# A change to a kernel

A Trainium2 kernel in Tile for eight cores. Each change is traced through the code before it is run; then its result is given, and at the end why.

## The inputs

From the reference program:

~~~python
D_MODEL = 1024
BATCH = 1
SEQ = 256
DEPTH = 2
GRID_W = 64
CTX_LEN = 256
HEAD_DIM = 64
NA_HEADS = 8
NA_WIDTH = NA_HEADS * HEAD_DIM
NA_WIN_ROWS = 8
NA_WIN_COLS = 16
NA_QBLOCK_COLS = 16
NA_KBLOCK_COLS = 2 * NA_WIN_COLS
LRU_WIDTH = D_MODEL // 2
LRU_BLOCKS = 8
LRU_BLOCK = LRU_WIDTH // LRU_BLOCKS
LRU_CONV_W = 4
LRU_C = 8.0
MIX_WIDTH = NA_WIDTH + LRU_WIDTH
MIX_IN_WIDTH = 3 * NA_WIDTH + 2 * LRU_WIDTH
FNET_GROUPS = 4
N_EXPERTS = 16
N_EXPERT_GROUPS = 4
EXPERTS_PER_GROUP = N_EXPERTS // N_EXPERT_GROUPS
TOP_K = 2
D_FF_EXPERT = 512
N_EVEN_LAYERS = (DEPTH + 1) // 2
N_ODD_LAYERS = DEPTH // 2
RMS_EPS = 1e-6
MASK_VALUE = -1e30
kernel_name = "hybrid_na_rglru_fnet_grouped_moe"
~~~

The reference program's inputs, by name, type and shape, before any split over the cores:

~~~text
x: bfloat16 [1, 256, 1024]
c: bfloat16 [1, 1024]
ctx: bfloat16 [1, 256, 1024]
c_ctx: bfloat16 [1024]
ada_w: bfloat16 [2, 1024, 6144]
ada_b: bfloat16 [2, 6144]
norm_mix: bfloat16 [2, 1024]
norm_ffn: bfloat16 [2, 1024]
mix_w_in: bfloat16 [1, 1024, 2560]
mix_w_out: bfloat16 [1, 1024, 1024]
na_q_norm: bfloat16 [1, 64]
na_k_norm: bfloat16 [1, 64]
na_rpb: bfloat16 [1, 8, 15, 31]
lru_conv_w: bfloat16 [1, 4, 512]
lru_conv_b: bfloat16 [1, 512]
lru_gate_r_w: bfloat16 [1, 2, 8, 64, 64]
lru_gate_r_b: bfloat16 [1, 2, 512]
lru_gate_i_w: bfloat16 [1, 2, 8, 64, 64]
lru_gate_i_b: bfloat16 [1, 2, 512]
lru_lambda: bfloat16 [1, 2, 512]
fnet_w_out: bfloat16 [1, 1024, 1024]
router_w: bfloat16 [1024, 16]
router_bias: bfloat16 [16]
moe_w_gate: bfloat16 [2, 16, 1024, 512]
moe_w_up: bfloat16 [2, 16, 1024, 512]
moe_w_down: bfloat16 [2, 16, 512, 1024]
~~~

## The kernel

This version passes the check below. Parts that the changes do not touch are left out, as marked.

~~~python
import contextlib
import ml_dtypes
import numpy as np
import concourse.bass as bass
from concourse import mybir
BF = mybir.dt.bfloat16
ET = mybir.EngineType
I32 = mybir.dt.int32
CAP = -1
F32 = mybir.dt.float32
AF = mybir.ActivationFunctionType
ALU = mybir.AluOpType
AX = mybir.AxisListType
ALL = ("core_a", "core_b", "hbm")
GROUPS = [list(range(8))]
EPS = 1e-6
MASK = -1e30
def input_shard_spec():
    return {
        "c": (None, ALL),
        "c_ctx": (ALL,),
        "ada_w": (None, ALL, None),
# ... lines 23 to 35 left out
def _consts():
    n = np.arange(256)
    ang = 2.0 * np.pi * ((n[:, None] * n[None, :]) % 256) / 256.0
    dft = np.stack([np.cos(ang) / 16.0, np.sin(ang) / 16.0, -np.sin(ang) / 16.0])
    dft = dft.reshape(3, 2, 128, 256).transpose(2, 0, 1, 3).astype(ml_dtypes.bfloat16)
    ident = np.eye(128, dtype=np.float32)
# ... lines 42 to 45 left out
    m = np.tile(np.where(ok, 0.0, MASK), (2, 4))
# ... lines 47 to 49 left out
def kernel(tc, ins, outs):
# ... lines 51 to 55 left out
    V, S, G, T, Y = nc.vector, nc.scalar, nc.gpsimd, nc.tensor, nc.sync
    def exchange(pairs, **pat):
        with tc.collective(replica_groups=GROUPS, shared_outs=[d for d, _ in pairs], sems=len(pairs)) as cc:
            ns = [cc.remote_dma_broadcast_einops(d, s, remote_sem=r, **pat) for (d, s), r in zip(pairs, cc.sems)]
            for (d, _), r, n in zip(pairs, cc.sems, ns):
                cc.wait_inc(r, n, acquire=[d])
    with tc.sbuf_pool(name="sb", bufs=1) as sb, tc.psum_pool(name="ps", bufs=1) as ps, tc.manual_schedule():
        def tl(name, shape, dt=BF, **kw):
            return sb.tile(shape, dt, name=name, **kw)
        def pt(name, shape, tag, dt=F32, bufs=1):
            return ps.tile(shape, dt, name=name, tag=tag, bufs=bufs)
# ... lines 67 to 69 left out
        S.dma_start(out=cs_raw[:, 0:1], in_=ins["c"].rearrange("o p -> p o"))
        S.dma_start(out=cs_raw[:, 1:2], in_=ins["c_ctx"].rearrange("(p o) -> p o", o=1))
        S.preload_act_table_set("natural_log_exp_and_others")
        ada = [tl("ada0", [128, 6144], tag="ada")]
        Y.dma_start(out=ada[0][:, 0:2048], in_=ins["ada_w"][0, :, 0:2048])
        xin = tl("xin", [128, 4, 1024], tag="xin")
        win = tl("win", [128, 8, 5, 64], tag="win")
        wsrc = ins["mix_w_in"][0].rearrange("(k p) (c h e) -> p k c h e", p=128, c=5, h=8)
        def load_x(i, nm):
            Y.dma_start(out=xin[:, 2 * i:2 * i + 2, :], in_=ins[nm][0].rearrange("(t p) d -> p t d", p=128))
        def load_win(c):
            sc = (0, 1, 3, 2, 4)[c]
            Y.dma_start(out=win[:, :, c, :], in_=wsrc[:, :, sc, bass.ds(pid, 1), :])
# ... lines 83 to 90 left out
        ident, flip, maskt = cm[:, 0:128], cm[:, 128:256], cm[:, 256:512]
# ... lines 92 to 95 left out
        G.dma_start(out=ident, in_=cm_d[:, 0:128])
        G.dma_start(out=aux_r[0:96, :], in_=ins["ada_b"].rearrange("l (q p) -> (l q) p", p=128))
        G.dma_start(out=aux_r[96:112, :], in_=ins["norm_mix"].rearrange("l (q p) -> (l q) p", p=128))
        G.dma_start(out=aux_r[112:128, :], in_=ins["norm_ffn"].rearrange("l (q p) -> (l q) p", p=128))
        G.dma_start(out=lrow[0:4], in_=bass.AP(ins["lru_conv_w"], 0, [[64, 4], [0, 2], [1, 64]]))
        G.dma_start(out=lrow[4:5], in_=bass.AP(ins["lru_conv_b"], 0, [[0, 1], [0, 2], [1, 64]]))
        G.dma_start(out=lrow[5:6], in_=bass.AP(ins["lru_gate_r_b"], 0, [[0, 1], [64, 2], [1, 64]]))
        G.dma_start(out=lrow[6:7], in_=bass.AP(ins["lru_gate_i_b"], 0, [[0, 1], [64, 2], [1, 64]]))
# ... lines 104 to 123 left out
        xo_r = tl("xo_r", [32, 1024], tag="xo_r")
# ... lines 125 to 127 left out
        wg, wu, wd = [], [], []
# ... lines 129 to 133 left out
        dft = tl("dft", [128, 3, 2, 256])
        iota1 = tl("iota1", [128, 1], F32)
        iotar = tl("iotar", [128, 1], I32)
        def load_gu(l):
            for e in range(2):
                for w, nm in ((wg, "moe_w_gate"), (wu, "moe_w_up")):
                    for k in range(8):
                        Y.dma_start(out=w[l][:, e, k], in_=ins[nm][l, e, k * 128:(k + 1) * 128, :])
        def load_d(l):
            for e in range(2):
                for k in range(4):
                    for a in range(2):
                        Y.dma_start(out=wd[l][:, e, k, 512 * a:512 * a + 512], in_=ins["moe_w_down"][l, e, k * 128:(k + 1) * 128, 512 * a:512 * a + 512])
        def load_fnet():
            for k in range(4):
                Y.dma_start(out=fw[:, 2 * k:2 * k + 2], in_=ins["fnet_w_out"][0, k * 256:(k + 1) * 256, :].rearrange("(k p) c -> p k c", p=128))
            for d in range(3):
                Y.dma_start(out=dft[:, d], in_=dft_d[:, d, :, :])
        def after_pool(t):
            G.memset(t, 0.0)
        ones = tl("ones", [128, 128])
        V.memset(ones[:], 1.0)
        wsink = tl("wsink", [128, 512])
        V.memset(wsink[:], 0.0)
        def warm(n, tile, N=256):
            for _ in range(n):
                T.matmul(tile, ones[:], wsink[:, 0:N], start=True, stop=True)
# ... lines 161 to 193 left out
        G.memset(win[0:1, 0, 3, 0:1], 0.0)
        cc1.wait_inc(cc1.sems[0], n1, acquire=[mr1[:]])
        open1.__exit__(None, None, None)
        late_loads()
# ... lines 198 to 200 left out
        xT = tl("xT", [128, 2, 8, 256], tag="xT")
        junk = tl("junk", [128, 2, 1024], tag="pnj")
        def tr_x(i, h):
            tp = pt("tp", [128, 4, 256], "c", BF, 2)
            for k in range(4):
                for t in range(2):
                    T.transpose(tp[:, k, t * 128:(t + 1) * 128], xin[:, 2 * i + t, (4 * h + k) * 128:(4 * h + k + 1) * 128], ident)
            return tp
        def stats(i):
            s2 = slice(2 * i, 2 * i + 2)
            S.activation(msx[:, s2], ssx[:, s2], AF.Ln, scale=1.0 / 1024, bias=epsb[:, 0:1])
            S.activation(rsx[:, s2], msx[:, s2], AF.Exp, scale=-0.5)
# ... lines 213 to 233 left out
        wL = tl("wL", [128, 8, 5, 64], tag="wL")
        wC = tl("wC", [128, 8, 3, 64])
        wlo = tl("wlo", [128, 8, 3, 64], tag="wlo")
        def abc(s, n):
            return A0[:, :, s:s + 1].broadcast_to([128, 8, n])
        def flat(a):
            return a.rearrange("p c e -> p (c e)")
# ... lines 241 to 301 left out
        def ctx_hi(t):
            for k in range(8):
                T.matmul(qp[2 + t][:, 64:256], xT[:, 1, k, t * 128:(t + 1) * 128], flat(wC[:, k]), start=(k == 0), stop=False)
        def ctx_lo(t):
            for k in range(8):
                T.matmul(qp[2 + t][:, 64:128], xT[:, 1, k, t * 128:(t + 1) * 128], wlo[:, k, 2], start=False, stop=(k == 7))
# ... lines 308 to 320 left out
        def conv_in(s):
            xbT[s] = pt(f"xbT{s}", [128, 256], "ec"[s], bufs=1 + s)
            for u in range(2):
                x = qx[:, (1 - s) * 2 + u, 128:192]
                T.transpose(xbT[s][0:64, u * 128:u * 128 + 128], x, identf[:])
                T.transpose(xbT[s][64:128, 128 - u * 128:256 - u * 128], x, identf[:, ::-1])
# ... lines 327 to 331 left out
        md2 = tl("md2", [128, 10, 8], F32)
        Am = tl("Am", [128, 3, 8], F32)
        def ada_mm(l, q0, nq):
            m2 = pt("m2", [128, 48, 2], "a")
            for q in range(nq):
                T.matmul(m2[:, q, :], ada[l][:, (q0 + q) * 128:(q0 + q + 1) * 128], cs[:, 0:4:2], start=True, stop=True)
            return m2
        def ada_sum(mr, nq, r0):
            dst = md2[:, r0:r0 + nq // 8, :].rearrange("p a b -> p (a b)")
            V.tensor_reduce(dst, mr[:].rearrange("p r f -> p f r"), AX.X, ALU.add)
            V.tensor_tensor(dst, dst, aux[:, 16 + r0 * 8:16 + r0 * 8 + nq], ALU.add)
        def am(i, q, g0):
            V.scalar_tensor_tensor(Am[:, i, :], md2[:, q, :], 1.0, aux[:, g0:g0 + 8], ALU.add, ALU.mult)
# ... lines 345 to 352 left out
        S.activation(ssf, ssf, AF.Ln, scale=1.0 / 64, bias=epsb[:, 0:1])
        S.activation(rsf, ssf, AF.Exp, scale=-0.5)
# ... lines 355 to 369 left out
        def dup(i, lo):
            return qx[:, 2 * i:2 * i + 2, lo:lo + 64].unsqueeze(2).broadcast_to([128, 2, 2, 64])
        def rbc(i, a):
            return rs[:, 2 * i:2 * i + 2, a:a + 1].unsqueeze(3).broadcast_to([128, 2, 2, 64])
# ... lines 374 to 399 left out
        KH = tl("KH", [128, 512])
        KL = tl("KL", [64, 512])
        QS = tl("QS", [128, 256])
# ... lines 403 to 418 left out
        PT = tl("PT", [128, 4, 2, 128])
# ... lines 420 to 441 left out
        wz = pt("wz", [128, 512], "c", bufs=2)
# ... lines 443 to 460 left out
        for k in range(8):
            T.transpose(xop[:, k, :], xo_r[:, k * 128:(k + 1) * 128], ident[0:32, 0:32])
        xres = tl("xres", [128, 8, 32], F32)
        mixs = tl("mixs", [128, 256])
        op = pt("op", [64, 256], "e")
        for kk in range(4):
            T.matmul(op[:], vb[:, kk, :], PT[:, kk].rearrange("p t q -> p (t q)"), start=(kk == 0), stop=(kk == 3))
        wz = pt("wz", [128, 512], "a")
        warm(5, wz[:], 512)
        S.copy(mixs[0:64, :], op[:])
        S.copy(xres[:], xop[:])
        yy = tl("yy", [64, 256], F32)
        V.tensor_tensor(yy[:], hh[0:64, 256:512], hh[64:128, 511:255:-1], ALU.add)
        V.tensor_tensor(mixs[64:128, :], yy[:], gel[:], ALU.mult)
        Bm = (1, 4, 7)
        G.iota(iotar[:], pattern=[[0, 1]], base=1, channel_multiplier=1)
        G.tensor_copy(iota1[:], iotar[:])
        rwf = tl("rwf", [128, 8, 16], F32)
        G.tensor_copy(rwf[:], rw[:])
        sq = tl("sq", [128, 8, 32])
        pieces = ((0, 4), (4, 6), (6, 8))
        def part(t, a, b):
            return t[:, 256 * a:256 * b].rearrange("p (s m t) -> p s m t", s=8, t=32)
        def pair(t, mp):
            a, b = [p for p in pieces if p[0] <= 2 * mp < p[1]][0]
            return part(t, a, b)[:, :, 2 * mp - a:2 * mp - a + 2, :].rearrange("p s m t -> p m s t")
        def evict_blocks(produce, yb, tags="bb"):
            for mp in range(4):
                yp = pt("yp", [128, 2, 256], tags[mp % 2], bufs=2)
                for j in range(2):
                    produce(2 * mp + j, yp[:, j, :])
                (S.copy if mp % 2 else V.tensor_copy)(pair(yb, mp), yp[:].rearrange("p m (s t) -> p m s t", s=8))
        def new_yb():
            return tl("yb", [128, 2048], tag="wL")
        def reduce_update(yb, gate, fill=None, busy=True, add=None):
            yr = tl("yr", [128, 2048], tag="yr")
            exchange([tuple(part(t, a, b).rearrange("p s m t -> p s (m t)") for t in (yr, yb)) for a, b in pieces], rearrange="R p S f -> S p R f")
            if fill:
                fill()
            zsb = pt("zsb", [128, 512], "c", bufs=2)
            warm(6 if busy else 4, zsb[:], 512)
            for a, b in pieces:
                n = b - a
                zs = pt("zs", [128, n, 32], "c", bufs=2)
                src = part(yr, a, b).rearrange("p s m t -> p s (m t)")
                for r in range(8):
                    T.matmul(zs[:].rearrange("p m t -> p (m t)"), ident, src[:, r], start=(r == 0), stop=(r == 7))
                tz = tl("tz", [128, n, 32], F32, tag="tz", bufs=2)
                V.tensor_tensor(tz[:], zs[:], gate[:, a:b].unsqueeze(2).broadcast_to([128, n, 32]), ALU.mult)
                if add:
                    add(a, b, tz[:], xres[:, a:b, :])
                else:
                    V.tensor_tensor(xres[:, a:b, :], tz[:], xres[:, a:b, :], ALU.add)
        def norm(l_i, warmups=6, split=True):
            xa = tl("xa", [128, 8, 32], F32, tag="xa")
            for a, c in pieces if split else ((0, 8),):
                b = slice(a, c)
                S.activation(sq[:, b, :], xres[:, b, :], AF.Square)
                V.tensor_tensor(xa[:, b], xres[:, b], Am[:, l_i, b].unsqueeze(2).broadcast_to([128, c - a, 32]), ALU.mult)
            sp_ = pt("sp_", [128, 256], "a")
            warm(warmups, sp_[:])
            for k in range(8):
                T.matmul(sp_[:, 0:32], ones[:], sq[:, k, :], start=(k == 0), stop=(k == 7))
            rt = tl("rt", [128, 32], F32, tag="rt")
            S.activation(rt[:], sp_[:, 0:32], AF.Ln, scale=1.0 / 1024, bias=epsb[:, 0:1])
            S.activation(rt[:], rt[:], AF.Exp, scale=-0.5)
            return xa, rt
        def finish_h(l_i, xa, rt, E=V):
            hl = tl("hl", [128, 2, 128], tag="hl", bufs=2)
            bm = md2[:, Bm[l_i], :].unsqueeze(2).broadcast_to([128, 8, 32])
            hx = tl("hx", [128, 8, 32], F32, tag="hx")
            for h in range(2):
                b = slice(4 * h, 4 * h + 4)
                E.tensor_tensor(hx[:, b], xa[:, b], rt[:].unsqueeze(1).broadcast_to([128, 4, 32]), ALU.mult)
                E.tensor_tensor(hl[:, h].rearrange("p (t k) -> p k t", k=4), hx[:, b], bm[:, b], ALU.add)
            return hl
        def send(cc, i, d, s, **pat):
            n = cc.remote_dma_broadcast_einops(d, s, remote_sem=cc.sems[i], **pat)
            cc.wait_inc(cc.sems[i], n, acquire=[d])
        def view(hall):
            return lambda k, t: hall[:, k // 4, slice(0, 8) if t is None else slice(4 * t, 4 * t + 4)].rearrange("p r (t k) -> p (r t) k", k=4)[:, :, k % 4]
        def router_bias_term(l_i):
            bmx = tl("bmx", [128, 8, 32], F32, tag="hx")
            G.tensor_copy(bmx[:], md2[:, Bm[l_i], :].unsqueeze(2).broadcast_to([128, 8, 32]))
            lp = pt("lpb", [32, 16], "a")
            for k in range(8):
                T.matmul(lp[:], bmx[:, k, :], rwf[:, k, :], start=(k == 0), stop=(k == 7))
            lb = tl("lb", [32, 16], F32, tag="lb")
            S.copy(lb[:], lp[:])
            return lb
        def rt_(name, shape, dt=F32):
            return tl("r_" + name, shape, dt, tag="r_" + name)
        def moe(l, fills=None, add=None):
            l_i = 2 * l
            xa, rt = norm(l_i, split=(l == 0))
            lp = pt("lp", [32, 16], "e")
            for k in range(8):
                T.matmul(lp[:], xa[:, k, :], rwf[:, k, :], start=(k == 0), stop=(k == 7))
            rj = rt_("j", [32, 32])
            rc = rt_("c", [32, 1])
            V.scalar_tensor_tensor(rj[:], rt[0:32, :], 1.0, identf[0:32, 0:32], ALU.mult, ALU.mult, accum_out=rc[:, 0:1])
            s_ = rt_("s", [32, 16])
            V.scalar_tensor_tensor(s_[:], lp[:], rc[:, 0:1], lbs[l][:], ALU.mult, ALU.add)
            S.activation(s_[:], s_[:], AF.Exp, scale=-1.0)
            hl = finish_h(l_i, xa, rt, G)
            S.preload_act_table(AF.Silu)
            if fills:
                fills[0]()
            else:
                wz = pt("wz", [128, 512], "c", bufs=2)
                warm(8, wz[:], 512)
            hall = tl("hall", [128, 2, 8, 128], tag="xT")
            gr = tl("gr", [32, 8, 2], tag="gr", bufs=2)
            mr = tl("mr", [32, 8, 1], F32, tag="mr", bufs=2)
            with tc.collective(replica_groups=GROUPS, shared_outs=[hall[:, 0], hall[:, 1], mr[:], gr[:]], sems=4) as cc:
                for h in range(2):
                    send(cc, h, hall[:, h], hl[:, h], repeat="R p f -> S p R f")
                V.tensor_scalar(s_[:], s_[:], 1.0, None, ALU.add)
                V.reciprocal(s_[:], s_[:])
                sel = rt_("sel", [32, 16])
                V.tensor_tensor(sel[:], s_[:], rb[:], ALU.add)
                s5 = sel[:].rearrange("p (q c) -> p q c", c=2)
                hi = rt_("hi", [32, 8])
                su = rt_("su", [32, 8])
                V.tensor_reduce(hi[:], s5, AX.X, ALU.max)
                V.tensor_reduce(su[:], s5, AX.X, ALU.add)
                hp = rt_("hp", [32, 4])
                sx = rt_("sx", [32, 4])
                V.tensor_reduce(hp[:], hi[:].rearrange("p (g c) -> p g c", c=2), AX.X, ALU.add)
                V.tensor_reduce(sx[:], su[:].rearrange("p (g c) -> p g c", c=2), AX.X, ALU.max)
                gs = rt_("gs", [32, 4])
                V.tensor_tensor(gs[:], hp[:], sx[:], ALU.max)
                gm = rt_("gm", [32, 1])
                V.tensor_reduce(gm[:], gs[:], AX.X, ALU.max)
                mk = rt_("mk", [32, 4])
                V.tensor_scalar(mk[:], gs[:], gm[:, 0:1], 1.0, ALU.is_ge, ALU.subtract)
                msel = rt_("msel", [32, 16])
                V.scalar_tensor_tensor(
                    msel[:].rearrange("p (g c) -> p g c", c=4), mk[:].unsqueeze(2).broadcast_to([32, 4, 4]), 1e30,
                    sel[:].rearrange("p (g c) -> p g c", c=4), ALU.mult, ALU.add)
                top = rt_("top", [32, 8])
                V.max(top[:], msel[:])
                h2 = rt_("h2", [32, 8])
                V.tensor_reduce(h2[:], msel[:].rearrange("p (q c) -> p q c", c=2), AX.X, ALU.max)
                m8 = rt_("m8", [32, 8, 1])
                V.tensor_scalar(m8[:, :, 0], h2[:], top[:, 1:2], None, ALU.is_ge)
                send(cc, 2, mr[:], m8[:], rearrange="R p S f -> S p R f")
                gt = rt_("gt", [32, 16])
                den = rt_("den", [32, 1])
                V.scalar_tensor_tensor(gt[:], msel[:], top[:, 1:2], s_[:], ALU.is_ge, ALU.mult, accum_out=den[:, 0:1])
                V.reciprocal(den[:], den[:])
                gb_ = rt_("gb", [32, 8, 2], BF)
                V.tensor_scalar(gb_[:].rearrange("p s e -> p (s e)"), gt[:], den[:, 0:1], None, ALU.mult)
                send(cc, 3, gr[:], gb_[:], rearrange="R p S f -> S p R f")
                after_pool(wd[l][0:1, 0, 0, 0:1])
                load_d(l)
                if l == 0:
                    load_gu(1)
            hk = view(hall)
            mb = tl("mb", [128, 4, 1024], tag="xin")
            htok = mb[:, 0:2]
            idb = ident[0:32, 0:32].unsqueeze(1).broadcast_to([32, 8, 32])
            exm = rt_("exm", [32, 8, 32], BF)
            V.tensor_tensor(exm[:], mr[:].broadcast_to([32, 8, 32]), idb, ALU.mult)
            tps = []
            for t in range(2):
                tp = pt("htp", [128, 8, 128], "c", BF, 2)
                for k in range(8):
                    T.transpose(tp[:, k, :], hk(k, t), ident)
                tps.append(tp)
            S.copy(htok[:, 1].rearrange("p (k d) -> p k d", k=8), tps[1][:])
            row = pt("row", [128, 256], "e")
            warm(2, row[:])
            T.matmul(row[:], ones[0:32, :], exm[:].rearrange("p r t -> p (r t)"), start=True, stop=True)
            if fills:
                fills[1]()
                exchange([(mrb[:], msb[:, 1])], repeat="R p f -> S p R f")
                fills[2]()
            else:
                wz = pt("wz", [128, 512], "c", bufs=2)
                warm(5, wz[:], 512)
            exg = rt_("exg", [32, 2, 8, 32], BF)
            for e in range(2):
                G.tensor_tensor(exg[:, e], gr[:, :, e].unsqueeze(2).broadcast_to([32, 8, 32]), idb, ALU.mult)
            cum = tl("cum", [128, 256], F32, tag="th0")
            V.tensor_tensor_scan(cum[:], onesf[:, 0:1].broadcast_to([128, 256]), row[:], 0.0, ALU.mult, ALU.add)
            cnt = tl("cnt", [1, 1], I32, tag="cnt", bufs=2)
            S.copy(cnt[:], cum[0:1, 255:256])
            slot = tl("slot", [128, 256], tag="slot")
            V.scalar_tensor_tensor(slot[:], cum[:], iota1[:, 0:1], row[:], ALU.is_equal, ALU.mult)
            V.tensor_copy(htok[:, 0].rearrange("p (k d) -> p k d", k=8), tps[0][:])
            stp = pt("stp", [128, 2, 128], "b", BF, 2)
            for t in range(2):
                T.transpose(stp[:, t, :], slot[:, 128 * t:128 * t + 128], ident)
            wz = pt("wz", [128, 512], "d", bufs=2)
            warm(2, wz[:], 512)
            tok = tl("tok", [128, 2, 128], tag="tok")
            S.copy(tok[:], stp[:])
            rv = nc.values_load(cnt[0:1, 0:1], engines=[ET.PE, ET.Activation, ET.DVE, ET.Pool, ET.SP],
                                skip_runtime_bounds_check_because="only compared, never used as an address")
            yb = new_yb()
            with tc.If(rv < CAP + 1) as cmp:
                sparse(l, mb, slot, tok, exg, yb)
            with cmp.Else():
                dense(l, hk, exg, yb, mb[:, 0:2])
            S.preload_act_table_set("natural_log_exp_and_others")
            if l == 0:
                wd.append(tl("wd1", [128, 2, 4, 1024], tag="wg0"))
            reduce_update(yb, md2[:, (3, 9)[l], :], None if l else fill0, add=add)
        def gate_rows(exg):
            grow = pt("grow", [128, 2, 256], "a")
            T.matmul(grow[:].rearrange("p e t -> p (e t)"), ones[0:32, :], exg[:].rearrange("p e r t -> p (e r t)"), start=True, stop=True)
            return grow
        def sparse(l, mb, slot, tok, exg, yb):
            htok = mb[:, 0:2]
            xg = mb[:, 2].rearrange("p (k s) -> p k s", k=8)
            for j in range(4):
                xp = pt("xgp", [128, 2, 128], "db"[j // 2], bufs=2)
                for k in range(2):
                    for t in range(2):
                        T.matmul(xp[:, k, :], htok[:, t, (2 * j + k) * 128:(2 * j + k + 1) * 128], tok[:, t, :], start=(t == 0), stop=(t == 1))
                if j % 2:
                    S.copy(xg[:, 2 * j:2 * j + 2, :], xp[:])
                else:
                    V.tensor_copy(xg[:, 2 * j:2 * j + 2, :], xp[:])
            act = tl("act_s", [128, 8, 128], tag="PT")
            aus = []
            gsl = rt_("gsl", [128, 2])
            gj = tl("gj", [128, 256], F32, tag="cum2")
            gd = tl("gd", [128, 2, 128], tag="gd")
            gw = None
            def gated(i):
                V.tensor_tensor(act[:, 2 * i:2 * i + 2, :], aus[i][:], gw[:, i // 2, :].unsqueeze(1).broadcast_to([128, 2, 128]), ALU.mult)
            for i in range(4):
                e, f0 = i // 2, 2 * (i % 2)
                gu = pt("gus", [128, 2, 2, 128], "c", bufs=2)
                for f in range(2):
                    for j, w in enumerate((wg[l], wu[l])):
                        for k in range(8):
                            T.matmul(gu[:, f, j, :], w[:, e, k, (f0 + f) * 128:(f0 + f + 1) * 128], xg[:, k, :], start=(k == 0), stop=(k == 7))
                sl = tl("sls", [128, 2, 128], F32, tag="sl", bufs=2)
                S.activation(sl[:], gu[:, :, 0, :], AF.Silu)
                au = tl(f"aus{i}", [128, 2, 128], F32, tag="aus", bufs=2)
                V.tensor_tensor(au[:], gu[:, :, 1, :], sl[:], ALU.mult)
                aus.append(au)
                if i == 0:
                    grow = gate_rows(exg)
                    for x in range(2):
                        V.scalar_tensor_tensor(gj[:], slot[:], 1.0, grow[:, x, :], ALU.mult, ALU.mult, accum_out=gsl[:, x:x + 1])
                    V.tensor_tensor(gd[:], ident.unsqueeze(1).broadcast_to([128, 2, 128]), gsl[:].unsqueeze(2).broadcast_to([128, 2, 128]), ALU.mult)
                elif i == 1:
                    gw = pt("gw", [128, 2, 128], "e")
                    T.matmul(gw[:].rearrange("p e s -> p (e s)"), ones[:], gd[:].rearrange("p e s -> p (e s)"), start=True, stop=True)
                    gated(0)
                    gated(1)
                else:
                    gated(i)
            ys = mb[:, 3]
            yq = [pt(f"ysp{q}", [128, 256], "dc"[q // 2], bufs=2) for q in range(4)]
            def down(q, e):
                for i in range(4 * e, 4 * e + 4):
                    T.matmul(yq[q][:], act[:, i, :], wd[l][:, e, i % 4, 256 * q:256 * q + 256], start=(i == 0), stop=(i == 7))
            def take(q):
                (S.copy if q % 2 else V.tensor_copy)(ys[:, 256 * q:256 * q + 256], yq[q][:])
            def scatter(q):
                yp = pt("yp", [128, 2, 256], "b", bufs=2)
                for j in range(2):
                    T.matmul(yp[:, j, :], ys[:, 256 * q + 128 * j:256 * q + 128 * j + 128], slot[:], start=True, stop=True)
                (V.tensor_copy if q in (1, 2) else S.copy)(pair(yb, q), yp[:].rearrange("p m (s t) -> p m s t", s=8))
            for q in range(4):
                down(q, 0)
            down(0, 1)
            take(0)
            down(1, 1)
            take(1)
            scatter(0)
            down(2, 1)
            take(2)
            scatter(1)
            down(3, 1)
            take(3)
            scatter(2)
            scatter(3)
        def dense(l, hk, exg, yb, tmp):
            gsr = tl("gsr", [128, 2, 256], tag="cum2")
            S.copy(gsr[:], gate_rows(exg)[:])
            act = tl("act", [128, 2, 4, 256], tag="qx")
            with tc.For_i(0, 2) as e:
                with tc.For_i(0, 4) as f:
                    gu = pt("gu", [128, 2, 256], "d", bufs=2)
                    for i, w in enumerate((wg[l], wu[l])):
                        for k in range(8):
                            wk = w[:, bass.ds(e, 1), k, bass.ds(f * 128, 128)].rearrange("p o f -> p (o f)")
                            T.matmul(gu[:, i, :], wk, hk(k, None), start=(k == 0), stop=(k == 7))
                    sl = tl("sl", [128, 256], F32, tag="sl", bufs=2)
                    S.activation(sl[:], gu[:, 0, :], AF.Silu)
                    au = tl("au", [128, 256], F32, tag="aus", bufs=2)
                    V.tensor_tensor(au[:], gu[:, 1, :], sl[:], ALU.mult)
                    ge = gsr[:, bass.ds(e, 1), :].rearrange("p o t -> p (o t)")
                    V.tensor_tensor(act[:, bass.ds(e, 1), bass.ds(f, 1), :].rearrange("p a o t -> p (a o t)"), au[:], ge, ALU.mult)
            tmp = tmp.rearrange("p a d -> p (a d)").rearrange("p (m t) -> p m t", t=256)
            with tc.For_i(0, 8) as m:
                yp = pt("ypd", [128, 256], "b", bufs=2)
                for i in range(8):
                    T.matmul(yp[:], wd[l][:, i // 4, i % 4, bass.ds(m * 128, 128)], act[:, i // 4, i % 4, :], start=(i == 0), stop=(i == 7))
                V.tensor_copy(tmp[:, bass.ds(m, 1), :].rearrange("p o t -> p (o t)"), yp[:])
            for q in range(4):
                V.tensor_copy(pair(yb, q), tmp[:, 2 * q:2 * q + 2, :].rearrange("p m (s t) -> p m s t", s=8))
        MM = tl("MM", [128, 8, 2, 128], tag="win")
        gf = tl("gf", [128, 1], F32)
        def spectrum(k0, k1):
            for k in range(k0, k1):
                g, at = k // 2, k % 2
                mp = pt("mp", [128, 2, 128], "d", bufs=2)
                for ci in range(2):
                    for bt in range(2):
                        T.matmul(mp[:, ci, :], dft[:, ci, bt, at * 128:at * 128 + 128], fw[:, g * 2 + bt, :], start=(bt == 0), stop=(bt == 1))
                S.copy(MM[:, k], mp[:])
        def fill0():
            ada_sum(mrb, 48, 4)
            am(1, 5, 104)
            am(2, 8, 120)
            V.tensor_copy(gf[:], md2[:, 6, bass.ds(pidv, 1)])
        S.preload_act_table_set("natural_log_exp_and_others")
        lbs = [router_bias_term(0)]
        yb = new_yb()
        evict_blocks(lambda m, o: T.matmul(o, wo[:, m * 128:(m + 1) * 128], mixs[:], start=True, stop=True), yb, "bd")
        reduce_update(yb, md2[:, 0, :], busy=False, fill=lambda: (after_pool(fw[0:1, 0, 0:1]), load_fnet()))
        mrb = None
        def fill_a():
            nonlocal m2b
            m2b = ada_mm(1, 0, 48)
            S.copy(msb[:, 0], m2b[:, 0:48, 0])
            wz = pt("wz", [128, 512], "c", bufs=2)
            warm(3, wz[:], 512)
            spectrum(0, 4)
        def fill_b():
            V.tensor_tensor(msb[:, 1], m2b[:, 0:48, 1], msb[:, 0], ALU.add)
            spectrum(4, 6)
        def fill_c():
            spectrum(6, 8)
        m2b = None
        msb = tl("msb", [128, 2, 48], F32)
        mrb = tl("mrb", [128, 8, 48], F32)
        moe(0, (fill_a, fill_b, fill_c))
        hl = finish_h(1, *norm(1))
        hall = tl("hall", [128, 2, 8, 128], tag="xT")
        exchange([(hall[:, h], hl[:, h]) for h in range(2)], repeat="R p f -> S p R f")
        wz = pt("wz", [128, 512], "c", bufs=2)
        warm(7, wz[:], 512)
        lbs.append(router_bias_term(2))
        hk = view(hall)
        U = tl("U", [128, 2, 256])
        for t in range(2):
            up = pt("up", [128, 256], "b", bufs=2)
            if t == 0:
                warm(4, up[:])
            for k in range(8):
                T.matmul(up[:], hk(k, t), MM[:, k].rearrange("p c n -> p (c n)"), start=(k == 0), stop=(k == 7))
            if t:
                S.copy(U[:, t, :], up[:])
            else:
                V.tensor_copy(U[:, t, :], up[:])
        fo = pt("fo", [128, 256], "e")
        n = 0
        for t in range(2):
            for ci, di in ((0, 0), (1, 2)):
                T.matmul(fo[:], U[:, t, ci * 128:(ci + 1) * 128], dft[:, di, t, :], start=(n == 0), stop=(n == 3))
                n += 1
        fs = tl("fs", [128, 8, 32], F32)
        V.tensor_scalar(fs[:].rearrange("p s t -> p (s t)"), fo[:], gf[:, 0:1], None, ALU.mult)
        fr = tl("fr", [128, 8, 32], F32)
        wz = pt("wz", [128, 512], "c", bufs=2)
        warm(5, wz[:], 512)
        exchange([(fr[:], fs[:])], rearrange="R p S f -> S p R f")
        V.tensor_tensor(xres[:], fr[:], xres[:], ALU.add)
        xo = tl("xo", [128, 8, 32])
        def add_out(a, b, z, x):
            V.tensor_tensor(xo[:, a:b], z, x, ALU.add)
        moe(1, add=add_out)
        xot = tl("xot", [32, 1024], tag="xo_r")
        for i, (a, b) in enumerate(pieces):
            tpo = pt("tpo", [32, (b - a) * 128], "eab"[i], BF, (1, 1, 2)[i])
            for k in range(a, b):
                T.transpose(tpo[:, (k - a) * 128:(k - a + 1) * 128], xo[:, k, :], ident)
            (V.tensor_copy if i == 1 else S.copy)(xot[:, 128 * a:128 * b], tpo[:])
        xall = tl("xall", [128, 8192], tag="wu0")
        alls = [xall[0:32, 1024 * a:1024 * b].rearrange("p (r d) -> p r d", r=8) for a, b in pieces]
        exchange([(d, xot[:, 128 * a:128 * b]) for d, (a, b) in zip(alls, pieces)], repeat="R p f -> S p R f")
        for i, (a, b) in enumerate(pieces):
            (S if i % 2 else Y).dma_start(out=out[0, :, 128 * a:128 * b].rearrange("(r p) d -> p r d", p=32), in_=alls[i])
~~~

## The check

Each version is built for the chip and then run in the instruction-level simulator with its race detector on. The run must end, and the outputs must be finite and agree with the reference within bounds. A version can fail by a data race, a semaphore race, a deadlock, NaN or inf, wrong values, a read of memory that it has not written, or a refusal by the build. The simulator fills memory that was never written with NaN and refuses most reads of bytes that still belong to an earlier tile. Tile gives a tile its slot at its first write; tiles of one tag take their slots in the order in which the code first writes them, while other ready work may be reordered; a deadlock over slots is found when the kernel is built. The race detector takes semaphore waits and drains, with what follows from them, as order. Queue order serves between TensorE's matmuls and transposes, except in the row-tile case below; on another engine it does not order a compute instruction's write after an earlier compute instruction's read, whatever the distance. It also counts as data races, when nothing orders them, two engines on one PSUM bank and 32-partition quadrant, reads included; two matmuls from different row tiles of one tiling mode into one bank and quadrant; and two Pool instructions in which different Q7 cores both read or both write the same 16 partitions, the cores being counted from each operand's start partition. A wait on an engine's compute instruction covers its earlier compute instructions. Most reads of SBUF or PSUM bytes last written under another tensor's name are refused, padding included.

## Change 1, to the kernel above

~~~diff
--- before.py
+++ after.py
@@ -6,6 +6,7 @@
 BF = mybir.dt.bfloat16
 ET = mybir.EngineType
 I32 = mybir.dt.int32
+FAST = -1
 CAP = -1
 F32 = mybir.dt.float32
 AF = mybir.ActivationFunctionType
@@ -475,6 +476,12 @@
         Bm = (1, 4, 7)
         G.iota(iotar[:], pattern=[[0, 1]], base=1, channel_multiplier=1)
         G.tensor_copy(iota1[:], iotar[:])
+        iota64 = tl("iota64", [128, 1], F32)
+        G.tensor_copy(iota64[0:64], iota1[0:64])
+        G.tensor_scalar(iota64[64:128], iota1[64:128], -64.0, None, ALU.add)
+        caps = tl("caps", [1, 2], F32)
+        G.memset(caps[:, 0:1], -float(FAST))
+        G.memset(caps[:, 1:2], -float(CAP))
         rwf = tl("rwf", [128, 8, 16], F32)
         G.tensor_copy(rwf[:], rw[:])
         sq = tl("sq", [128, 8, 32])
@@ -490,8 +497,18 @@
                 for j in range(2):
                     produce(2 * mp + j, yp[:, j, :])
                 (S.copy if mp % 2 else V.tensor_copy)(pair(yb, mp), yp[:].rearrange("p m (s t) -> p m s t", s=8))
+        yb1 = tl("yb", [128, 2048], tag="wL")
+        hall = tl("hall", [128, 2, 8, 128], tag="xT")
+        gr = tl("gr", [32, 8, 2])
+        mr = tl("mr", [32, 8, 2])
+        ma = tl("ma", [32, 8, 24])
+        over = tl("over", [1, 2], F32)
+        cum = tl("cum", [128, 256], F32, tag="th0")
+        slot = tl("slot", [128, 256])
+        tok = tl("tok", [128, 2, 128])
+        mb = tl("mb", [128, 4, 1024], tag="xin")
         def new_yb():
-            return tl("yb", [128, 2048], tag="wL")
+            return yb1
         def reduce_update(yb, gate, fill=None, busy=True, add=None):
             yr = tl("yr", [128, 2048], tag="yr")
             exchange([tuple(part(t, a, b).rearrange("p s m t -> p s (m t)") for t in (yr, yb)) for a, b in pieces], rearrange="R p S f -> S p R f")
@@ -550,7 +567,7 @@
             return lb
         def rt_(name, shape, dt=F32):
             return tl("r_" + name, shape, dt, tag="r_" + name)
-        def moe(l, fills=None, add=None):
+        def moe(l, fills=None, add=None, then=None):
             l_i = 2 * l
             xa, rt = norm(l_i, split=(l == 0))
             lp = pt("lp", [32, 16], "e")
@@ -569,10 +586,7 @@
             else:
                 wz = pt("wz", [128, 512], "c", bufs=2)
                 warm(8, wz[:], 512)
-            hall = tl("hall", [128, 2, 8, 128], tag="xT")
-            gr = tl("gr", [32, 8, 2], tag="gr", bufs=2)
-            mr = tl("mr", [32, 8, 1], F32, tag="mr", bufs=2)
-            with tc.collective(replica_groups=GROUPS, shared_outs=[hall[:, 0], hall[:, 1], mr[:], gr[:]], sems=4) as cc:
+            with tc.collective(replica_groups=GROUPS, shared_outs=[hall[:, 0], hall[:, 1], mr[:], ma[:], gr[:]], sems=5) as cc:
                 for h in range(2):
                     send(cc, h, hall[:, h], hl[:, h], repeat="R p f -> S p R f")
                 V.tensor_scalar(s_[:], s_[:], 1.0, None, ALU.add)
@@ -600,28 +614,24 @@
                     sel[:].rearrange("p (g c) -> p g c", c=4), ALU.mult, ALU.add)
                 top = rt_("top", [32, 8])
                 V.max(top[:], msel[:])
-                h2 = rt_("h2", [32, 8])
-                V.tensor_reduce(h2[:], msel[:].rearrange("p (q c) -> p q c", c=2), AX.X, ALU.max)
-                m8 = rt_("m8", [32, 8, 1])
-                V.tensor_scalar(m8[:, :, 0], h2[:], top[:, 1:2], None, ALU.is_ge)
-                send(cc, 2, mr[:], m8[:], rearrange="R p S f -> S p R f")
+                mk24 = rt_("mk24", [32, 24], BF)
+                V.tensor_scalar(mk24[:, 0:16], msel[:], top[:, 1:2], None, ALU.is_ge)
+                send(cc, 2, mr[:], mk24[:, 0:16].rearrange("p (s e) -> p s e", e=2), rearrange="R p S f -> S p R f")
+                V.tensor_reduce(mk24[:, 16:24], mk24[:, 0:16].rearrange("p (s e) -> p s e", e=2), AX.X, ALU.max)
+                send(cc, 3, ma[:], mk24[:], repeat="R p f -> S p R f")
                 gt = rt_("gt", [32, 16])
                 den = rt_("den", [32, 1])
                 V.scalar_tensor_tensor(gt[:], msel[:], top[:, 1:2], s_[:], ALU.is_ge, ALU.mult, accum_out=den[:, 0:1])
                 V.reciprocal(den[:], den[:])
                 gb_ = rt_("gb", [32, 8, 2], BF)
                 V.tensor_scalar(gb_[:].rearrange("p s e -> p (s e)"), gt[:], den[:, 0:1], None, ALU.mult)
-                send(cc, 3, gr[:], gb_[:], rearrange="R p S f -> S p R f")
+                send(cc, 4, gr[:], gb_[:], rearrange="R p S f -> S p R f")
                 after_pool(wd[l][0:1, 0, 0, 0:1])
                 load_d(l)
                 if l == 0:
                     load_gu(1)
             hk = view(hall)
-            mb = tl("mb", [128, 4, 1024], tag="xin")
             htok = mb[:, 0:2]
-            idb = ident[0:32, 0:32].unsqueeze(1).broadcast_to([32, 8, 32])
-            exm = rt_("exm", [32, 8, 32], BF)
-            V.tensor_tensor(exm[:], mr[:].broadcast_to([32, 8, 32]), idb, ALU.mult)
             tps = []
             for t in range(2):
                 tp = pt("htp", [128, 8, 128], "c", BF, 2)
@@ -631,58 +641,75 @@
             S.copy(htok[:, 1].rearrange("p (k d) -> p k d", k=8), tps[1][:])
             row = pt("row", [128, 256], "e")
             warm(2, row[:])
-            T.matmul(row[:], ones[0:32, :], exm[:].rearrange("p r t -> p (r t)"), start=True, stop=True)
+            by_expert(row, mr)
+            cntp = pt("cntp", [1, 24], "a")
+            for r in range(8):
+                T.matmul(cntp[:], ones[0:32, 0:1], ma[:, r, :], start=(r == 0), stop=(r == 7))
+            oj = rt_("oj", [1, 24])
+            S.activation(oj[:, 0:16], cntp[:, 0:16], AF.Relu, bias=caps[:, 0:1], accum_out=over[:, 0:1])
+            S.activation(oj[:, 16:24], cntp[:, 16:24], AF.Relu, bias=caps[:, 1:2], accum_out=over[:, 1:2])
             if fills:
                 fills[1]()
                 exchange([(mrb[:], msb[:, 1])], repeat="R p f -> S p R f")
                 fills[2]()
             else:
                 wz = pt("wz", [128, 512], "c", bufs=2)
-                warm(5, wz[:], 512)
-            exg = rt_("exg", [32, 2, 8, 32], BF)
+                warm(2, wz[:], 512)
+            slots(row, iota64)
+            V.tensor_copy(htok[:, 0].rearrange("p (k d) -> p k d", k=8), tps[0][:])
+            slots_to_tokens()
+            engines = [ET.PE, ET.Activation, ET.DVE, ET.Pool, ET.SP]
+            why = "only compared, never used as an address"
+            rv = nc.values_load(over[0:1, 0:1].bitcast(I32), engines=engines, skip_runtime_bounds_check_because=why)
+            def finish():
+                S.preload_act_table_set("natural_log_exp_and_others")
+                if l == 0:
+                    wd[1:] = [wg[0][:].rearrange("p e k f -> p (e k f)").rearrange("p (e k f) -> p e k f", e=2, k=4)]
+                reduce_update(yb, md2[:, (3, 9)[l], :], None if l else fill0, add=add)
+                then()
+            yb = new_yb()
+            with tc.If(rv < 1) as cmp:
+                few(l, mb, slot, tok, gr, yb)
+                finish()
+            with cmp.Else():
+                rv2 = nc.values_load(over[0:1, 1:2].bitcast(I32), engines=engines, skip_runtime_bounds_check_because=why)
+                idb = ident[0:32, 0:32].unsqueeze(1).broadcast_to([32, 8, 32])
+                exg = rt_("exg", [32, 2, 8, 32], BF)
+                for e in range(2):
+                    G.tensor_tensor(exg[:, e], gr[:, :, e].unsqueeze(2).broadcast_to([32, 8, 32]), idb, ALU.mult)
+                mu = rt_("mu", [32, 8], BF)
+                V.tensor_reduce(mu[:], mr[:], AX.X, ALU.max)
+                exm = rt_("exm", [32, 8, 32], BF)
+                V.tensor_tensor(exm[:], mu[:].unsqueeze(2).broadcast_to([32, 8, 32]), idb, ALU.mult)
+                row = pt("row", [128, 256], "e")
+                T.matmul(row[:], ones[0:32, :], exm[:].rearrange("p r t -> p (r t)"), start=True, stop=True)
+                slots(row, iota1)
+                slots_to_tokens()
+                with tc.If(rv2 < 1) as cmp2:
+                    sparse(l, mb, slot, tok, exg, yb)
+                with cmp2.Else():
+                    dense(l, hk, exg, yb, mb[:, 0:2])
+                finish()
+        def by_expert(out_, src):
             for e in range(2):
-                G.tensor_tensor(exg[:, e], gr[:, :, e].unsqueeze(2).broadcast_to([32, 8, 32]), idb, ALU.mult)
-            cum = tl("cum", [128, 256], F32, tag="th0")
+                for r in range(8):
+                    T.matmul(out_[64 * e:64 * e + 64, 32 * r:32 * r + 32], src[:, r, e:e + 1].broadcast_to([32, 64]), ident[0:32, 0:32], start=True, stop=True)
+        def slots(row, index):
             V.tensor_tensor_scan(cum[:], onesf[:, 0:1].broadcast_to([128, 256]), row[:], 0.0, ALU.mult, ALU.add)
-            cnt = tl("cnt", [1, 1], I32, tag="cnt", bufs=2)
-            S.copy(cnt[:], cum[0:1, 255:256])
-            slot = tl("slot", [128, 256], tag="slot")
-            V.scalar_tensor_tensor(slot[:], cum[:], iota1[:, 0:1], row[:], ALU.is_equal, ALU.mult)
-            V.tensor_copy(htok[:, 0].rearrange("p (k d) -> p k d", k=8), tps[0][:])
+            V.scalar_tensor_tensor(slot[:], cum[:], index[:, 0:1], row[:], ALU.is_equal, ALU.mult)
+        def slots_to_tokens():
             stp = pt("stp", [128, 2, 128], "b", BF, 2)
             for t in range(2):
                 T.transpose(stp[:, t, :], slot[:, 128 * t:128 * t + 128], ident)
             wz = pt("wz", [128, 512], "d", bufs=2)
             warm(2, wz[:], 512)
-            tok = tl("tok", [128, 2, 128], tag="tok")
             S.copy(tok[:], stp[:])
-            rv = nc.values_load(cnt[0:1, 0:1], engines=[ET.PE, ET.Activation, ET.DVE, ET.Pool, ET.SP],
-                                skip_runtime_bounds_check_because="only compared, never used as an address")
-            yb = new_yb()
-            with tc.If(rv < CAP + 1) as cmp:
-                sparse(l, mb, slot, tok, exg, yb)
-            with cmp.Else():
-                dense(l, hk, exg, yb, mb[:, 0:2])
-            S.preload_act_table_set("natural_log_exp_and_others")
-            if l == 0:
-                wd.append(tl("wd1", [128, 2, 4, 1024], tag="wg0"))
-            reduce_update(yb, md2[:, (3, 9)[l], :], None if l else fill0, add=add)
         def gate_rows(exg):
             grow = pt("grow", [128, 2, 256], "a")
             T.matmul(grow[:].rearrange("p e t -> p (e t)"), ones[0:32, :], exg[:].rearrange("p e r t -> p (e r t)"), start=True, stop=True)
             return grow
         def sparse(l, mb, slot, tok, exg, yb):
-            htok = mb[:, 0:2]
-            xg = mb[:, 2].rearrange("p (k s) -> p k s", k=8)
-            for j in range(4):
-                xp = pt("xgp", [128, 2, 128], "db"[j // 2], bufs=2)
-                for k in range(2):
-                    for t in range(2):
-                        T.matmul(xp[:, k, :], htok[:, t, (2 * j + k) * 128:(2 * j + k + 1) * 128], tok[:, t, :], start=(t == 0), stop=(t == 1))
-                if j % 2:
-                    S.copy(xg[:, 2 * j:2 * j + 2, :], xp[:])
-                else:
-                    V.tensor_copy(xg[:, 2 * j:2 * j + 2, :], xp[:])
+            xg = gather(mb, tok)
             act = tl("act_s", [128, 8, 128], tag="PT")
             aus = []
             gsl = rt_("gsl", [128, 2])
@@ -715,32 +742,67 @@
                     gated(1)
                 else:
                     gated(i)
+            down_scatter(l, mb, lambda q, e, yq: [
+                T.matmul(yq[:], act[:, i, :], wd[l][:, e, i % 4, 256 * q:256 * q + 256], start=(i == 0), stop=(i == 7))
+                for i in range(4 * e, 4 * e + 4)], slot, yb)
+        def down_scatter(l, mb, produce, weights, yb):
             ys = mb[:, 3]
             yq = [pt(f"ysp{q}", [128, 256], "dc"[q // 2], bufs=2) for q in range(4)]
-            def down(q, e):
-                for i in range(4 * e, 4 * e + 4):
-                    T.matmul(yq[q][:], act[:, i, :], wd[l][:, e, i % 4, 256 * q:256 * q + 256], start=(i == 0), stop=(i == 7))
             def take(q):
                 (S.copy if q % 2 else V.tensor_copy)(ys[:, 256 * q:256 * q + 256], yq[q][:])
             def scatter(q):
                 yp = pt("yp", [128, 2, 256], "b", bufs=2)
                 for j in range(2):
-                    T.matmul(yp[:, j, :], ys[:, 256 * q + 128 * j:256 * q + 128 * j + 128], slot[:], start=True, stop=True)
+                    T.matmul(yp[:, j, :], ys[:, 256 * q + 128 * j:256 * q + 128 * j + 128], weights[:], start=True, stop=True)
                 (V.tensor_copy if q in (1, 2) else S.copy)(pair(yb, q), yp[:].rearrange("p m (s t) -> p m s t", s=8))
             for q in range(4):
-                down(q, 0)
-            down(0, 1)
+                produce(q, 0, yq[q])
+            produce(0, 1, yq[0])
             take(0)
-            down(1, 1)
+            produce(1, 1, yq[1])
             take(1)
             scatter(0)
-            down(2, 1)
+            produce(2, 1, yq[2])
             take(2)
             scatter(1)
-            down(3, 1)
+            produce(3, 1, yq[3])
             take(3)
             scatter(2)
             scatter(3)
+        def gather(mb, tok):
+            htok = mb[:, 0:2]
+            xg = mb[:, 2].rearrange("p (k s) -> p k s", k=8)
+            for j in range(4):
+                xp = pt("xgp", [128, 2, 128], "db"[j // 2], bufs=2)
+                for k in range(2):
+                    for t in range(2):
+                        T.matmul(xp[:, k, :], htok[:, t, (2 * j + k) * 128:(2 * j + k + 1) * 128], tok[:, t, :], start=(t == 0), stop=(t == 1))
+                if j % 2:
+                    S.copy(xg[:, 2 * j:2 * j + 2, :], xp[:])
+                else:
+                    V.tensor_copy(xg[:, 2 * j:2 * j + 2, :], xp[:])
+            return xg
+        def few(l, mb, slot, tok, gr, yb):
+            xg = gather(mb, tok)
+            act = tl("act_f", [128, 2, 4, 64], tag="PT")
+            slotg = tl("slotg", [128, 256], tag="slotg")
+            for i in range(4):
+                e, f0 = i // 2, 2 * (i % 2)
+                gu = pt("gus", [128, 2, 2, 64], "c", bufs=2)
+                for f in range(2):
+                    for j, w in enumerate((wg[l], wu[l])):
+                        for k in range(8):
+                            T.matmul(gu[:, f, j, :], w[:, e, k, (f0 + f) * 128:(f0 + f + 1) * 128], xg[:, k, 64 * e:64 * e + 64], start=(k == 0), stop=(k == 7))
+                sl = tl("sls", [128, 2, 64], F32, tag="sl", bufs=2)
+                S.activation(sl[:], gu[:, :, 0, :], AF.Silu)
+                V.tensor_tensor(act[:, e, f0:f0 + 2, :], gu[:, :, 1, :], sl[:], ALU.mult)
+                if i == 0:
+                    grow = pt("grow", [128, 256], "a")
+                    by_expert(grow, gr)
+                    V.tensor_tensor(slotg[:], slot[:], grow[:], ALU.mult)
+            down_scatter(l, mb, lambda q, e, yq: [
+                T.matmul(yq[64 * e:64 * e + 64, :], act[:, e, f, :], wd[l][:, e, f, 256 * q:256 * q + 256], start=(f == 0), stop=(f == 3))
+                for f in range(4)], slotg, yb)
         def dense(l, hk, exg, yb, tmp):
             gsr = tl("gsr", [128, 2, 256], tag="cum2")
             S.copy(gsr[:], gate_rows(exg)[:])
@@ -782,7 +844,7 @@
             am(2, 8, 120)
             V.tensor_copy(gf[:], md2[:, 6, bass.ds(pidv, 1)])
         S.preload_act_table_set("natural_log_exp_and_others")
-        lbs = [router_bias_term(0)]
+        lbs = {0: router_bias_term(0)}
         yb = new_yb()
         evict_blocks(lambda m, o: T.matmul(o, wo[:, m * 128:(m + 1) * 128], mixs[:], start=True, stop=True), yb, "bd")
         reduce_update(yb, md2[:, 0, :], busy=False, fill=lambda: (after_pool(fw[0:1, 0, 0:1]), load_fnet()))
@@ -802,50 +864,51 @@
         m2b = None
         msb = tl("msb", [128, 2, 48], F32)
         mrb = tl("mrb", [128, 8, 48], F32)
-        moe(0, (fill_a, fill_b, fill_c))
-        hl = finish_h(1, *norm(1))
-        hall = tl("hall", [128, 2, 8, 128], tag="xT")
-        exchange([(hall[:, h], hl[:, h]) for h in range(2)], repeat="R p f -> S p R f")
-        wz = pt("wz", [128, 512], "c", bufs=2)
-        warm(7, wz[:], 512)
-        lbs.append(router_bias_term(2))
-        hk = view(hall)
-        U = tl("U", [128, 2, 256])
-        for t in range(2):
-            up = pt("up", [128, 256], "b", bufs=2)
-            if t == 0:
-                warm(4, up[:])
-            for k in range(8):
-                T.matmul(up[:], hk(k, t), MM[:, k].rearrange("p c n -> p (c n)"), start=(k == 0), stop=(k == 7))
-            if t:
-                S.copy(U[:, t, :], up[:])
-            else:
-                V.tensor_copy(U[:, t, :], up[:])
-        fo = pt("fo", [128, 256], "e")
-        n = 0
-        for t in range(2):
-            for ci, di in ((0, 0), (1, 2)):
-                T.matmul(fo[:], U[:, t, ci * 128:(ci + 1) * 128], dft[:, di, t, :], start=(n == 0), stop=(n == 3))
-                n += 1
-        fs = tl("fs", [128, 8, 32], F32)
-        V.tensor_scalar(fs[:].rearrange("p s t -> p (s t)"), fo[:], gf[:, 0:1], None, ALU.mult)
-        fr = tl("fr", [128, 8, 32], F32)
-        wz = pt("wz", [128, 512], "c", bufs=2)
-        warm(5, wz[:], 512)
-        exchange([(fr[:], fs[:])], rearrange="R p S f -> S p R f")
-        V.tensor_tensor(xres[:], fr[:], xres[:], ALU.add)
-        xo = tl("xo", [128, 8, 32])
-        def add_out(a, b, z, x):
-            V.tensor_tensor(xo[:, a:b], z, x, ALU.add)
-        moe(1, add=add_out)
-        xot = tl("xot", [32, 1024], tag="xo_r")
-        for i, (a, b) in enumerate(pieces):
-            tpo = pt("tpo", [32, (b - a) * 128], "eab"[i], BF, (1, 1, 2)[i])
-            for k in range(a, b):
-                T.transpose(tpo[:, (k - a) * 128:(k - a + 1) * 128], xo[:, k, :], ident)
-            (V.tensor_copy if i == 1 else S.copy)(xot[:, 128 * a:128 * b], tpo[:])
-        xall = tl("xall", [128, 8192], tag="wu0")
-        alls = [xall[0:32, 1024 * a:1024 * b].rearrange("p (r d) -> p r d", r=8) for a, b in pieces]
-        exchange([(d, xot[:, 128 * a:128 * b]) for d, (a, b) in zip(alls, pieces)], repeat="R p f -> S p R f")
-        for i, (a, b) in enumerate(pieces):
-            (S if i % 2 else Y).dma_start(out=out[0, :, 128 * a:128 * b].rearrange("(r p) d -> p r d", p=32), in_=alls[i])
+        def rest():
+            hl = finish_h(1, *norm(1))
+            exchange([(hall[:, h], hl[:, h]) for h in range(2)], repeat="R p f -> S p R f")
+            wz = pt("wz", [128, 512], "c", bufs=2)
+            warm(7, wz[:], 512)
+            lbs[1] = router_bias_term(2)
+            hk = view(hall)
+            U = tl("U", [128, 2, 256])
+            for t in range(2):
+                up = pt("up", [128, 256], "b", bufs=2)
+                if t == 0:
+                    warm(4, up[:])
+                for k in range(8):
+                    T.matmul(up[:], hk(k, t), MM[:, k].rearrange("p c n -> p (c n)"), start=(k == 0), stop=(k == 7))
+                if t:
+                    S.copy(U[:, t, :], up[:])
+                else:
+                    V.tensor_copy(U[:, t, :], up[:])
+            fo = pt("fo", [128, 256], "e")
+            n = 0
+            for t in range(2):
+                for ci, di in ((0, 0), (1, 2)):
+                    T.matmul(fo[:], U[:, t, ci * 128:(ci + 1) * 128], dft[:, di, t, :], start=(n == 0), stop=(n == 3))
+                    n += 1
+            fs = tl("fs", [128, 8, 32], F32)
+            V.tensor_scalar(fs[:].rearrange("p s t -> p (s t)"), fo[:], gf[:, 0:1], None, ALU.mult)
+            fr = tl("fr", [128, 8, 32], F32)
+            wz = pt("wz", [128, 512], "c", bufs=2)
+            warm(5, wz[:], 512)
+            exchange([(fr[:], fs[:])], rearrange="R p S f -> S p R f")
+            V.tensor_tensor(xres[:], fr[:], xres[:], ALU.add)
+            xo = tl("xo", [128, 8, 32])
+            xot = tl("xot", [32, 1024], tag="xo_r")
+            def add_out(a, b, z, x):
+                V.tensor_tensor(xo[:, a:b], z, x, ALU.add)
+            def turn():
+                for i, (a, b) in enumerate(pieces):
+                    tpo = pt("tpo", [32, (b - a) * 128], "eab"[i], BF, (1, 1, 2)[i])
+                    for k in range(a, b):
+                        T.transpose(tpo[:, (k - a) * 128:(k - a + 1) * 128], xo[:, k, :], ident)
+                    (V.tensor_copy if i == 1 else S.copy)(xot[:, 128 * a:128 * b], tpo[:])
+            moe(1, add=add_out, then=turn)
+            xall = wu[0][:].rearrange("p e k f -> p (e k f)")
+            alls = [xall[0:32, 1024 * a:1024 * b].rearrange("p (r d) -> p r d", r=8) for a, b in pieces]
+            exchange([(d, xot[:, 128 * a:128 * b]) for d, (a, b) in zip(alls, pieces)], repeat="R p f -> S p R f")
+            for i, (a, b) in enumerate(pieces):
+                Y.dma_start(out=out[0, :, 128 * a:128 * b].rearrange("(r p) d -> p r d", p=32), in_=alls[i])
+        moe(0, (fill_a, fill_b, fill_c), then=rest)
~~~

### Trace

1. Hunks in order.
 - `FAST = -1` is added.
 - `iota64` and `caps` are written by Pool, with one Pool instruction starting at partition 64.
 - `yb1`, `hall`, `gr`, `mr`, `ma`, `over`, `cum`, `slot`, `tok` and `mb` become single tiles (tags `wL`, `xT`, `th0`, `xin` and own names).
 - `moe` gains `then`. Its collective has five semaphores, and `mk24` replaces `m8`.
 - `by_expert` fills `row` (bank tag `e`), `cntp` takes tag `a`, and two Relu activations write `over`.
 - The branch is now `rv < 1` / Else with a nested `rv2 < 1`, and `finish` is traced in both arms.
 - `wd[1]` becomes a view of `wg[0]`.
 - `gather`, `down_scatter` and `few` are new or moved.
 - `lbs` becomes a dict, `rest()` wraps the tail, and `xall` is a view of `wu[0]`.

2. Which arm runs? `caps` holds `-float(-1)` = 1.0 in both columns. `cntp` holds counts of at least 0, so each Relu term is at least 1: `over[0,0]` is at least 16.0 and `over[0,1]` at least 8.0. Bitcast to int32, 16.0 is 0x41800000, far above 1. Both tests are false, so `dense` runs, as with `rv < 0` before. `few` and `sparse` are only built.

3. Could cores take different arms, with collectives inside? `ma` is broadcast by `repeat="R p f -> S p R f"`, and each core sums all eight `ma[:, r, :]`. `over` is therefore the same everywhere, and the branches agree.

4. Router masks: `mk24[:, 0:16]` is written, send 2 reads columns 0 to 15, the reduce writes 16 to 23, and send 3 reads all 24. Nothing overwrites bytes that a send reads. Max over two bf16 0/1 values is exact. `mr` is [32,8,2] bf16, and the source rearranged with e=2 is [32,8,2]. The five `shared_outs` match the five sends.

5. `by_expert`: the stationary is `src[:, r, e:e+1].broadcast_to([32, 64])`, K=32 and M=64; the moving operand is `ident[0:32, 0:32]`. For e=0, r=0 the output is partitions 0-63, columns 0-31. For e=0, r=7 it is columns 224-255. For e=1, r=7 it is partitions 64-127. All use row tile 0. Each `start=True` clears only written-bits, and nothing accumulates in `row`, so the data stay. All 128 × 256 values are covered before the scan reads them.

6. Else arm: `mu`, `exm` and `exg` are rebuilt, and `row` is rewritten by K=32, M=128 with `start=True`. `slots(row, iota1)` and `slots_to_tokens` rewrite `slot` and `tok` before use. `dense` reads `gr` through `exg`, `hall` through `hk`, and writes `yb` through `pair` for all four pairs. It writes `mb[:, 0:2]` before copying out. No unwritten byte is read there.

7. `few`, built only: `yq[64 * e:64 * e + 64, :]` has M=64 at start partitions 0 and 64. The PSUM page of the Trainium skill says a first matmul clears the bank only on the quadrants it writes, so e=1's start leaves e=0's sums alone. Each `gu` column block has its own eight-step group, run one after another. Shapes agree: `act` [128,2,4,64], K=128.

8. Is tag `a` held when `cntp` needs it? For l=0, `fills[0]()` writes `m2b` in `a` (bufs=1), and its last reader is `V.tensor_tensor(msb[:, 1], m2b[:, 0:48, 1], ...)` in `fills[1]()`, after `cntp` in the code. The first `cntp` matmul must wait for that Vector read. That read needs `m2b` and `msb[:, 0]`, both produced earlier, and nothing from `cntp`. It is ready work that may go ahead of the blocked write, so no cycle follows. A strictly linear allocation would stick here, but the stated rule permits the reordering.

9. Tag `c` at l=1: `htp` 0 and 1 fill both slots, and tile 1 is freed by `S.copy(htok[:, 1]...)` before `wz` needs one. Tag `e`: the outer `row` is read by `slots` before the Else `row` is written. These close.

10. Reused single tiles across cores: could a second-layer send hit `hall`, `gr` or `mr` still being read? A core sends layer-two data only after `reduce_update`, which needs every core's `yb`, produced after its reads. `wd[1]` is a view under `wg[0]`'s name, written by `load_d(1)` after a Pool memset, and `xall` is written by the exchange before the output DMAs read it. 2·8·512 = 8192 = 2·4·1024 if `wg[0]` has the indexed shape; its declaration is left out. Names agree.

11. `oj` and `over`: ScalarE reads `cntp` from PSUM and `caps` from SBUF, both legal. Relu is in every table set, by the skill's ScalarE page, so the Silu preload does no harm. SBUF growth is roughly a kilobyte per partition, and the total cannot be formed.

12. Pool neighbours of the added instructions: `G.tensor_copy(iota1[:], iotar[:])`; `G.tensor_copy(iota64[0:64], iota1[0:64])`; `G.tensor_scalar(iota64[64:128], iota1[64:128], ...)`; two memsets of `caps`; `G.tensor_copy(rwf[:], rw[:])`. With cores counted from the operand's start, the `tensor_scalar` uses core 0 on partitions 64-79, core 1 on 80-95, core 2 on 96-111 and core 3 on 112-127. The full-height `rwf` copy uses core 4 on 64-79, up to core 7 on 112-127.

13. Are those two ordered? The `tensor_scalar` reads what the `iota1` copy wrote, so a dependency orders it after that copy; the earlier neighbour closes. The later neighbour shares no bytes: `rwf` and `rw` against `iota64` and `iota1`. A tracker working on bytes has no edge to emit. The `caps` memsets touch only partition 0 and carry no such edge either. The GPSIMD page of the Trainium skill says consecutive Pool instructions are no barrier between the Q7 cores. So core 0 may be reading and writing partitions 64-79 for `iota64` while core 4 reads and writes the same partitions for `rwf`. The check names exactly that pattern, both reading or both writing the same 16 partitions, as a data race. No printed line puts a wait between them.

14. Does the rule require shared bytes? Its wording includes two reads, which could not conflict on bytes, so it reads as a rule on partitions. That is the remaining doubt.

15. Weighing: arithmetic, branches and shapes hold on the path that runs. Two places carry risk. The `cntp` slot wait closes by reordering. The Pool pair around `iota64[64:128]` is left open by the printed lines and would be met early, before the first MoE layer. The forecast is a data race there, with a pass the main alternative.

Verdict before the run: it fails with a data race (chance of passing: 40 in 100).

### Result

The version passed the check.

## Why change 1 passed

A near version deadlocked:

~~~text
concourse.bass_interp.DeadlockException: Deadlock detected!
Tile hall_1474 (needed by I-1475, InstRemoteDMABroadcastHostgenTriggerAnt from kernel.py::59) is waiting for a slot of tag 'xT' of pool 'sb' (bufs=1); all of that tag's slots are held by hall_941.
If the tiles on a line above must be live at the same time, raise bufs= for their tag or give some of them another tag.
Core 0, ins I-1476, InstRegisterAlu from kernel.py::59 deadlocked waiting for instruction I-1475, InstRemoteDMABroadcastHostgenTriggerAnt from kernel.py::59 to start in instruction I-1476
[cut]
~~~

From that version to this one (the hunks that bear on the fault; 9 others are left out):

~~~diff
--- before.py
+++ after.py
@@ -498,6 +498,16 @@
                     produce(2 * mp + j, yp[:, j, :])
                 (S.copy if mp % 2 else V.tensor_copy)(pair(yb, mp), yp[:].rearrange("p m (s t) -> p m s t", s=8))
+        yb1 = tl("yb", [128, 2048], tag="wL")
+        hall = tl("hall", [128, 2, 8, 128], tag="xT")
+        gr = tl("gr", [32, 8, 2])
+        mr = tl("mr", [32, 8, 2])
+        ma = tl("ma", [32, 8, 24])
+        over = tl("over", [1, 2], F32)
+        cum = tl("cum", [128, 256], F32, tag="th0")
+        slot = tl("slot", [128, 256])
+        tok = tl("tok", [128, 2, 128])
+        mb = tl("mb", [128, 4, 1024], tag="xin")
         def new_yb():
-            return tl("yb", [128, 2048], tag="wL")
+            return yb1
         def reduce_update(yb, gate, fill=None, busy=True, add=None):
             yr = tl("yr", [128, 2048], tag="yr")
@@ -577,8 +587,4 @@
                 wz = pt("wz", [128, 512], "c", bufs=2)
                 warm(8, wz[:], 512)
-            hall = tl("hall", [128, 2, 8, 128], tag="xT")
-            gr = tl("gr", [32, 8, 2], tag="gr", bufs=2)
-            mr = tl("mr", [32, 8, 2], tag="mr", bufs=2)
-            ma = tl("ma", [32, 8, 24], tag="ma", bufs=2)
             with tc.collective(replica_groups=GROUPS, shared_outs=[hall[:, 0], hall[:, 1], mr[:], ma[:], gr[:]], sems=5) as cc:
                 for h in range(2):
@@ -868,5 +867,4 @@
         def rest():
             hl = finish_h(1, *norm(1))
-            hall = tl("hall", [128, 2, 8, 128], tag="xT")
             exchange([(hall[:, h], hl[:, h]) for h in range(2)], repeat="R p f -> S p R f")
             wz = pt("wz", [128, 512], "c", bufs=2)
~~~

The riskiest place is `hall` across the two arms of `with tc.If(rv < 1) as cmp:`. The first arm calls `few(...)` and then `finish()`, whose `then()` traces `rest()`, and that sends into `hall` again. The Else arm is traced later and still reads the first layer's `hall` through `hk` in `dense`.

In the near version `rest()` declared its own `hall = tl("hall", [128, 2, 8, 128], tag="xT")`. Its first write needs the only slot of `xT`. The older tile cannot be released until its last traced reader, which sits in the Else arm. The message gives the tag, `bufs=1`, holder `hall_941` and waiter `hall_1474`. The waiting instruction is a broadcast from `exchange`, so the waiter is likely the one in the first arm's `rest()`; the message does not name the arm.

The passing version declares `hall` once, before `moe`, and drops both later declarations. The second broadcast therefore asks for no slot, and only the order of reads and writes of one tile remains. `reduce_update` supplies that order between cores for this broadcast: no core finishes it before receiving every peer's `yb`, which each produces after reading `hall`. For the later broadcast into `hall`, in `moe(1)`, the exchange of `fs` into `fr` does the same.

The rule comes from the message together with the code: with one buffer, a tile is held at least until all its traced accesses, reads and writes, are done, those in another arm included.

The trace in hindsight. Step 13 went wrong as a forecast. It took `G.tensor_scalar(iota64[64:128], ...)` and `G.tensor_copy(rwf[:], rw[:])` for a race because no printed line puts a wait between them, but in Tile the waits are generated and none is printed. That the two share no bytes is no answer by itself, since the check's rule counts partitions; the GPSIMD page's warning concerns reading what another core wrote in the preceding instruction. Step 14 raised the doubt over shared bytes, and step 15 still forecast a data race. The run reported no race there; it settles nothing for the chip.

Steps 6 and 7 went through the two arms for data and shapes but never asked which tiles live across both. Step 10 cleared the reuse of `hall` by peers' data alone. The order `few`, `finish()`, then Else with `dense(l, hk, ...)`, beside the `tag="xT"` declaration moved above `moe`, would have shown what the single tile is for. Step 8's slot argument stands; the pass agrees with it.

To carry over. When a continuation is traced inside both arms of a branch, check for each single-buffer tag whether the first arm declares a new tile while the Else arm still reads the old one; one tile declared before the branch needs no second slot, but its cross-core reuse still has to be ordered.
